# A change to a kernel

A Trainium2 kernel in Tile for eight cores. Each change is traced through the code before it is run; then its result is given, and at the end why.

## The inputs

From the reference program:

~~~python
D_MODEL = 1024
BATCH = 1
SEQ = 2048
DEPTH = 1
GRID_W = 64
CTX_LEN = 256
HEAD_DIM = 64
ATTN_WIDTH = D_MODEL // 2
N_Q_HEADS = ATTN_WIDTH // HEAD_DIM
N_KV_HEADS = N_Q_HEADS // 4
Q_PER_KV = N_Q_HEADS // N_KV_HEADS
KV_WIDTH = N_KV_HEADS * HEAD_DIM
WINDOW = 128
BLOCK = 128
ROPE_BASE = 10000.0
RWKV_WIDTH = D_MODEL // 2
RWKV_HEAD_DIM = 64
RWKV_HEADS = RWKV_WIDTH // RWKV_HEAD_DIM
DECAY_LORA = 32
ICLR_LORA = 32
GATE_LORA = 96
RWKV_IN_WIDTH = 3 * RWKV_WIDTH + DECAY_LORA + ICLR_LORA + GATE_LORA
SHORT_CONV = 3
N_BRANCHES = 2
IN_WIDTH = ATTN_WIDTH + 2 * KV_WIDTH + RWKV_IN_WIDTH + N_BRANCHES * D_MODEL
D_FF = 4 * D_MODEL
N_MOD = 6
NORM_EPS = 1e-6
LNX_EPS = 1e-5 * RWKV_HEAD_DIM
IN_SPLITS = [ATTN_WIDTH, ATTN_WIDTH + KV_WIDTH, ATTN_WIDTH + 2 * KV_WIDTH,
             ATTN_WIDTH + 2 * KV_WIDTH + RWKV_IN_WIDTH]
kernel_name = "hybrid_gqa_rwkv7_dit_block"
_drawn_inputs = setup_float32
def setup_float32(seed: int = 0) -> dict:
    key = jax.random.key(0)
    ks = iter(jax.random.split(key, 32))
    def nrm(shape, s):
        return jax.random.normal(next(ks), shape, jnp.float32) * s
    D = D_MODEL
    L = DEPTH
    conv_base = jnp.asarray([0.25, 1.0, 0.25], jnp.float32)[None, :, None]
    return {
        "x": nrm((BATCH, SEQ, D), 1.0),
        "c": nrm((BATCH, D), 1.0),
        "ctx": nrm((BATCH, CTX_LEN, D), 1.0),
        "c_ctx": nrm((D,), 1.0),
        "w_ada": nrm((L, D, N_MOD * D), 0.5 * D ** -0.5),
        "b_ada": nrm((L, N_MOD * D), 0.02),
        "norm1_g": 1.0 + nrm((L, D), 0.05),
        "w_in": nrm((L, D, IN_WIDTH), D ** -0.5),
        "sink": nrm((L, N_Q_HEADS), 0.5),
        "conv_w": conv_base + nrm((L, SHORT_CONV, RWKV_IN_WIDTH), 0.05),
        "decay_w0": nrm((L, 2, RWKV_WIDTH), 0.5),
        "decay_w2": nrm((L, 2, DECAY_LORA, RWKV_WIDTH), DECAY_LORA ** -0.5),
        "iclr_a0": nrm((L, 2, RWKV_WIDTH), 0.5),
        "iclr_a2": nrm((L, 2, ICLR_LORA, RWKV_WIDTH), ICLR_LORA ** -0.5),
        "gate_g2": nrm((L, GATE_LORA, RWKV_WIDTH), GATE_LORA ** -0.5),
        "k_k": 1.0 + nrm((L, RWKV_WIDTH), 0.1),
        "k_a": 1.0 + nrm((L, RWKV_WIDTH), 0.1),
        "r_k": nrm((L, RWKV_HEADS, RWKV_HEAD_DIM), 0.1),
        "lnx_w": 1.0 + nrm((L, RWKV_WIDTH), 0.05),
        "lnx_b": nrm((L, RWKV_WIDTH), 0.02),
        "w_branch_attn": nrm((L, ATTN_WIDTH, D), ATTN_WIDTH ** -0.5),
        "w_branch_rwkv": nrm((L, RWKV_WIDTH, D), RWKV_WIDTH ** -0.5),
        "w_out": nrm((L, D, D), D ** -0.5),
        "norm2_g": 1.0 + nrm((L, D), 0.05),
        "w_mlp_up": nrm((L, D, D_FF), D ** -0.5),
        "w_mlp_down": nrm((L, D_FF, D), D_FF ** -0.5),
        "norm_f_g": 1.0 + nrm((D,), 0.05),
    }
def setup_float32(seed=0):
    import zlib
    import numpy as np
    out = dict(_drawn_inputs(seed))
    spreads = {}
    factors = {'ctx': 5.159,
     'norm1_g': 3.713,
     'sink': 8.0,
     'decay_w0': 3.491,
     'decay_w2': 3.727,
     'k_k': 200.0,
     'k_a': 3.036,
     'lnx_w': 64.0,
     'lnx_b': 200.0,
     'norm2_g': 8.0}
    for name, (base, spread) in spreads.items():
        noise = np.random.default_rng([zlib.crc32(name.encode()), seed]).standard_normal(out[name].shape)
        drawn = base * np.exp(spread * noise) if base else spread * noise
        out[name] = jnp.asarray(drawn.astype(out[name].dtype))
    for name, factor in factors.items():
        out[name] = (out[name] * factor).astype(out[name].dtype)
    return out
def setup_inputs():
    return {k: jnp.asarray(v).astype(jnp.bfloat16) for k, v in setup_float32(0).items()}
~~~

## The kernel

This version passes the check below. Parts that the changes do not touch are left out, as marked.

~~~python
import numpy as np
import concourse.bass as bass
from concourse import mybir
from concourse.kernels.custom_comms.mesh import tile_mesh_allgather_device, tile_mesh_alltoall_device
F32 = mybir.dt.float32
BF = mybir.dt.bfloat16
ALU = mybir.AluOpType
AF = mybir.ActivationFunctionType
AXX = mybir.AxisListType.X
PSUM = bass.MemoryType.PSUM
GRP = [list(range(8))]
ALL8 = ("core_a", "core_b", "hbm")
C0 = 19.4
DEC = float(np.exp(-0.5) / 2)
NEG = -30000.0
STAG = 3
def input_shard_spec():
    return {
        "x": (None, ALL8, None),
        "ctx": (None, ALL8, None),
        "decay_w0": (None, None, ALL8),
        "decay_w2": (None, None, None, ALL8),
# ... lines 23 to 30 left out
def _bf16(a):
    import ml_dtypes
    return np.ascontiguousarray(np.asarray(a, np.float32).astype(ml_dtypes.bfloat16))
def _consts():
    i = np.arange(128)
    ident = np.eye(128, dtype=np.float32)
    J, I = i[:, None], i[None, :]
# ... lines 38 to 40 left out
    m1 = np.concatenate([mf, mr], 0)
# ... lines 42 to 76 left out
def _nbytes(shape, dt):
    n = 4 if dt == F32 else 2
    for s in shape[1:]:
        n *= s
    return n
def kernel(tc, ins, outs):
    nc = tc.nc
    out = outs[0]
    TS, TT, STT = nc.vector.tensor_scalar, nc.vector.tensor_tensor, nc.vector.scalar_tensor_tensor
    PTT, PTS = nc.gpsimd.tensor_tensor, nc.gpsimd.tensor_scalar
    MM, TR = nc.tensor.matmul, nc.tensor.transpose
    ACT = nc.scalar.activation
    ld = nc.sync.dma_start
    g = nc.gpsimd.dma_start
    VC = nc.vector.tensor_copy
    def AC(out, in_):
        nc.scalar.copy(out=out, in_=in_)
# ... lines 94 to 98 left out
    P = tc.alloc_tile_pool(name="persist", bufs=1)
    A = tc.alloc_tile_pool(name="arena", bufs=1)
    def pt(shape, dt, name):
        return P.tile(shape, dt, name=name)
    hs = [slice(0, 64), slice(64, 128)]
    class Reg:
        def __init__(self, start_kb):
            self.o = int(start_kb * 1024)
        def __call__(self, shape, dt, name, bufs=1):
            n = (_nbytes(shape, dt) + 31) // 32 * 32
            o = self.o
            self.o += n * bufs
            def make():
                return A.tile(shape, dt, name=name, tag=name, bufs=bufs, offset=o)
            return make
    def one(reg, shape, dt, name):
        return reg(shape, dt, name)()
# ... lines 116 to 120 left out
    PR = one(rX, [32, 128], BF, "PR")
# ... lines 122 to 128 left out
    xnTB = one(rH, [128, 8, 128], BF, "xnTB")
    halo = one(rH, [128, 8, 256], BF, "halo")
    mallA = one(rH, [2, 8, 2, 128], BF, "mallA")
    rZ = Reg(160)
    wada = one(rZ, [128, 8, 6, 128], BF, "wada")
    rZ.o += 8192
    mrow = one(rZ, [2, 6, 128], BF, "mrow")
# ... lines 136 to 139 left out
    K = pt([128, cpacked.shape[1]], BF, "K")
    ko = [0]
    def kc(n):
        ko[0] += n
        return K[:, ko[0] - n : ko[0]]
# ... lines 145 to 148 left out
    PN = one(rX, [8, 128], BF, "PN")
    nc.vector.memset(PR[:], 0.0)
    ld(out=xt[:, 0], in_=xv[0])
    ld(out=xc[:], in_=ins["ctx"][0])
    ld(out=xt[:, 1], in_=xv[1])
# ... lines 154 to 157 left out
    la(out=PN[:], in_=ins["norm1_g"][0].rearrange("(k p) -> k p", p=128))
    pid = nc.partition_id()
    wa = ins["w_ada"][0].rearrange("(p k) (j c) -> p k j c", k=8, j=6)
    for j in (0, 1):
        ld(out=wada[:, :, j], in_=wa[:, :, j, bass.ds(pid * 128, 128)])
    bview = ins["b_ada"][:].rearrange("o (j c) -> o j c", j=6)
    ld(out=bada[:], in_=bview[:, :, bass.ds(pid * 128, 128)])
    w_in = ins["w_in"][0].rearrange("(k p) n -> p k n", p=128)
    for j, o in enumerate((768, 768 + 512, 768 + 1024)):
        ld(out=wown[:, :, j * 64 : j * 64 + 64], in_=w_in[:, :, bass.ds(pid * 64 + o, 64)])
    nc.gpsimd.tensor_copy(out=wown[0:1, 0, 192:193], in_=xt[0:1, 1, 0:1])
    ld(out=wown[:, :, 192:256], in_=w_in[:, :, 2304:2368])
    nc.gpsimd.tensor_copy(out=PR[0:32, 0:128], in_=xt[0:32, 1, 0:128])
    ld(out=PR[0:1, :], in_=ins["decay_w0"][:].rearrange("o d c -> o (d c)"))
    ld(out=PR[1:2, :], in_=ins["iclr_a0"][:].rearrange("o d c -> o (d c)"))
    cw = ins["conv_w"][0]
    ld(out=PR[5:8, 0:64], in_=cw[:, bass.ds(pid * 64, 64)])
    ld(out=PR[5:8, 64:128], in_=cw[:, bass.ds(pid * 64 + 512, 64)])
    ld(out=PR[8:11, 0:64], in_=cw[:, bass.ds(pid * 64 + 1024, 64)])
    ld(out=PR[8:11, 64:128], in_=cw[:, 1536:1600])
    ld(out=PR[2:3, 0:64], in_=ins["k_k"][:, :])
    ld(out=PR[3:4, 0:64], in_=ins["k_a"][:, :])
    ld(out=PR[4:5, 0:64], in_=ins["r_k"][0])
    ld(out=PR[11:14, 0:96], in_=cw[:, 1600:1696])
    ld(out=PR[24:32, :], in_=ins["norm2_g"][0].rearrange("(k p) -> k p", p=128))
    zW = pt([128, 128], BF, "zW")
    aW = pt([128, 128], BF, "aW")
    nc.gpsimd.memset(zW[:], 0.0)
    nc.gpsimd.memset(aW[:], 0.0)
    for d in range(2):
        ld(out=zW[64:96, d * 64 : d * 64 + 64], in_=ins["decay_w2"][0, d])
        ld(out=aW[96:128, d * 64 : d * 64 + 64], in_=ins["iclr_a2"][0, d])
    ss = pt([128, 4], F32, "ss")
    nc.vector.memset(ss[:], 1.0)
    mhalf = pt([128, 4], F32, "mhalf")
    nc.gpsimd.memset(mhalf[:], -0.5)
    ones2 = pt([1, 2], BF, "ones2")
    nc.vector.memset(ones2[:], 1.0)
    rmask = pt([128, 512], F32, "rmask")
    nc.gpsimd.memset(rmask[:], 1.0)
    nc.gpsimd.memset(rmask[:].rearrange("p (t c) -> p t c", c=64)[:, :, 0:1], 0.0)
    rstd = pt([128, 4], F32, "rstd")
    ACT(out=ss[0:1, 3:4], in_=ss[0:1, 3:4], func=AF.Tanh)
    dcol = pt([128, 12], F32, "dcol")
    nc.gpsimd.memset(dcol[0:64, 6:7], C0)
    nc.gpsimd.memset(dcol[64:128, 6:7], -C0)
    nc.gpsimd.memset(dcol[0:64, 7:8], -C0)
    nc.gpsimd.memset(dcol[64:128, 7:8], C0)
    rkc = pt([128, 2], BF, "rkc")
    nc.gpsimd.memset(rkc[:, 1:2], 0.5)
    PS0 = tc.alloc_tile_pool(name="ps0", bufs=2, space=PSUM)
    STT(out=junk[:, 0], in0=xt[:, 0], scalar=1.0, in1=xt[:, 0], op0=ALU.mult, op1=ALU.mult, accum_out=ss[:, 0:1])
    ACT(out=junk[0:32, 1], in_=xc[:], func=AF.Square, accum_out=ss[0:32, 2:3])
    ACT(out=junk[:, 1], in_=xt[:, 1], func=AF.Square, accum_out=ss[:, 1:2])
    for a, b in ((0, 1), (2, 3), (1, 2)):
        PTS(out=rstd[:, a:b], in0=ss[:, a:b], scalar1=1.0 / 1024, scalar2=1e-6, op0=ALU.mult, op1=ALU.add)
        PTT(out=rstd[:, a:b], in0=rstd[:, a:b], in1=mhalf[:, a:b], op=ALU.pow)
    TS(out=xn[:, 0], in0=xt[:, 0], scalar1=rstd[:, 0:1], scalar2=None, op0=ALU.mult)
    TS(out=xcn[:], in0=xc[:], scalar1=rstd[0:32, 2:3], scalar2=None, op0=ALU.mult)
    def sendA(kt):
        pst = PS0.tile([128, 4, 160], BF, name="pstA", tag="pst")
# ... lines 219 to 224 left out
        if kt == 0:
            VC(out=xnTA[:, kt : kt + 4], in_=pst[:])
        else:
            nc.scalar.copy(out=xnTA[0:1, kt, 0:1], in_=mrow[0:1, 0, 0:1])
            AC(xnTA[:, kt : kt + 4], pst[:])
        tile_mesh_allgather_device(tc, hallA[kt // 4][:], xnTA[:, kt : kt + 4], "R p k n -> S p R k n", replica_groups=GRP, stream=f"h{kt // 4}")
    sendA(0)
    cbf = cb[:].rearrange("p j k -> p (j k)")
    ACT(out=th0[:], in_=cbf, func=AF.Tanh, scale=0.5)
    TS(out=th0[:], in0=th0[:], scalar1=0.5, scalar2=0.5, op0=ALU.mult, op1=ALU.add)
    TT(out=sc[:].rearrange("p j k -> p (j k)"), in0=th0[:], in1=cbf, op=ALU.mult)
    def modrows(pm, j0, j1):
        n = (j1 - j0) * 128
        MM(pm, lhsT=ones2[:], rhs=bada[:, j0:j1, :].rearrange("p j c -> p (j c)"), start=True, stop=False)
        for kt in range(8):
            MM(pm, lhsT=sc[:, :, kt], rhs=wada[:, kt, j0:j1, :], start=False, stop=kt == 7)
        AC(mrow[:, j0:j1, :].rearrange("p j c -> p (j c)"), pm)
    pm0 = PS0.tile([2, 512], F32, name="pm", tag="pm", bufs=1)
# ... lines 243 to 246 left out
    for kt in range(0, 8, 4):
        pst = PS0.tile([128, 4, 128], BF, name="pstB", tag="pst")
# ... lines 249 to 253 left out
    tile_mesh_allgather_device(tc, hallB[:], xnTB[:], "R p k n -> S p R k n", replica_groups=GRP, stream="h2")
    lnw = pt([128, 2, 4, 64], BF, "lnw")
    sinkb = pt([128, 8], BF, "sinkb")
    flg = pt([128, 2], F32, "flg")
# ... lines 258 to 261 left out
    pn = PS0.tile([128, 8], BF, name="pn", tag="pst")
# ... lines 263 to 266 left out
    pc = PS0.tile([128, 2, 8, 2], F32, name="pc", tag="pst")
# ... lines 268 to 273 left out
    def scalecol(jj, gc):
        for q in range(2):
            STT(out=mc[:, jj, :, q], in0=mc[:, jj, :, q], scalar=1.0, in1=gc, op0=ALU.add, op1=ALU.mult)
    scalecol(1, cn1[:])
    pb = PS0.tile([128, 2, 2], F32, name="pb", tag="pst")
    for gr in range(2):
        for kt in range(8):
# ... lines 281 to 283 left out
    for kt in range(8):
        TS(out=wlat[:, kt], in0=wown[:, kt], scalar1=mc[:, 1, kt, 0:1], scalar2=None, op0=ALU.mult)
        ACT(out=wctx[:, kt], in_=wown[:, kt], func=AF.Copy, scale=mc[:, 1, kt, 1:2])
    PS0.release()
    SP_ = tc.alloc_tile_pool(name="pss", bufs=1, space=PSUM)
    AP_ = tc.alloc_tile_pool(name="psa", bufs=2, space=PSUM)
    M = tc.alloc_tile_pool(name="psm", bufs=4, space=PSUM)
    def mps(name, dt=F32, shape=None):
        return M.tile(shape or [128, 512], dt, name=name, tag="m")
    def aps(name, dt=F32, shape=None):
        return AP_.tile(shape or [128, 512], dt, name=name, tag="a")
    rU = Reg(0)
    uRK = one(rU, [128, 2308], BF, "uRK")
    uV = one(rU, [128, 2308], BF, "uV")
    rQ = Reg(36)
    hm = one(rQ, [128, 8, 768], BF, "hm")
    wqkv = one(rQ, [128, 8, 768], BF, "wqkv")
    whg = one(rQ, [128, 8, 96], BF, "whg")
    wgm = rQ([128, 8, 2, 128], BF, "wg", bufs=2)
    for u in (uRK, uV):
        nc.gpsimd.memset(u[:, 0:1], 0.0)
        nc.gpsimd.memset(u[:, 257:259], 0.0)
        nc.gpsimd.memset(u[:, 2307:2308], 0.0)
    def pjmm(pj, gr, which, q, k0, k1):
        n = 256 if which == "c" else 512
        for kt in range(k0, k1):
            if which == "c":
                rhs = hallA[kt // 4][:, :, kt % 4, 0:32]
            elif which == 0:
                rhs = hallA[kt // 4][:, 4 * q : 4 * q + 4, kt % 4, 32:160]
            else:
                rhs = hallB[:, 4 * q : 4 * q + 4, kt, :]
            MM(pj[:, 0:n], lhsT=(wctx if which == "c" else wlat)[:, kt, gr * 128 : gr * 128 + 128], rhs=rhs, start=kt == 0, stop=kt == 7)
    def pjout(pj, gr, which, q):
        u = (uRK, uV)[gr]
        if which == "c":
            dst, src, b = u[:, 1:257], pj[:, 0:256], bown[:, gr, 1:2]
        else:
            dst = u[:, 259:2307].rearrange("p (r t c) -> p r t c", r=8, t=2)[:, 4 * q : 4 * q + 4, which, :]
            src, b = pj[:].rearrange("p (r c) -> p r c", c=128), bown[:, gr, 0:1]
        if gr == 0:
            ACT(out=dst, in_=src, func=AF.Identity, bias=b)
        else:
            TS(out=dst, in0=src, scalar1=b, scalar2=None, op0=ALU.add)
    def proj(which, q):
        for gr in range(2):
            pj = mps("pj")
            pjmm(pj, gr, which, q, 0, 8)
            pjout(pj, gr, which, q)
    rK = Reg(70)
    KR = one(rK, [128, 36, 2, 64], BF, "KR")
    BE = one(rK, [128, 2304], BF, "BE")
    KH = one(rK, [128, 2304], BF, "KH")
    Bt = one(rK, [128, 2304], BF, "Bt")
    rW = Reg(9.25)
    wk = {}
    def wt(shape, dt, name, bufs=1, reg=rW):
        if name not in wk:
            wk[name] = reg(shape, dt, name, bufs=bufs)
        return wk[name]()
    n2s = pt([128, 36], F32, "n2s")
    bon = pt([128, 18], F32, "bon")
    Pst = pt([128, 36], F32, "Pst")
    rord = [3, 2, 1, 0] + list(range(35, 3, -1))
    rpos = {c: n for n, c in enumerate(rord)}
    v64 = lambda ap: ap.rearrange("p (t c) -> p t c", c=64)
    def prep(t0, n, uo):
        nt, tl = n // 64, t0 // 64
        s = slice(t0, t0 + n)
        def conv(d0, u):
            p = mps("pcv")
            for t in range(3):
                MM(p[:, 0:n], lhsT=dg[:, d0 + t], rhs=u[:, uo + t - 1 : uo + t - 1 + n], start=t == 0, stop=t == 2)
            return p
        pB = conv(6, uV)
        AC(out=Bt[:, s], in_=pB[:, 0:n])
        ACT(out=Bt[64:96, s], in_=pB[64:96, 0:n], func=AF.Tanh)
        pz = mps("pz")
        MM(pz[:, 0:n], lhsT=zW[:], rhs=Bt[:, s], start=True, stop=True)
        lw = wt([128, 512], F32, "lw", 2)
        ACT(out=lw[:, 0:n], in_=pz[:, 0:n], func=AF.Tanh, scale=0.5, bias=dcol[:, 0:1])
        pa = mps("pa")
        MM(pa[:, 0:n], lhsT=aW[:], rhs=Bt[:, s], start=True, stop=True)
        tha = wt([128, 512], BF, "tha", 2)
        ACT(out=tha[:, 0:n], in_=pa[:, 0:n], func=AF.Tanh, scale=0.5, bias=dcol[:, 1:2])
        U = wt([128, 512], F32, "U", 2)
        nc.gpsimd.memset(v64(U[64:128, 0:n])[:, :, 0:1], 0.0)
        TS(out=U[0:64, 0:n], in0=lw[0:64, 0:n], scalar1=-DEC, scalar2=-DEC, op0=ALU.mult, op1=ALU.add)
        TS(out=v64(U[64:128, 0:n])[:, :, 1:64], in0=v64(lw[64:128, 0:n])[:, :, 0:63], scalar1=DEC, scalar2=DEC, op0=ALU.mult, op1=ALU.add)
        nc.vector.tensor_tensor_scan(out=U[:, 0:n], data0=rmask[:, 0:n], data1=U[:, 0:n], initial=0.0, op0=ALU.mult, op1=ALU.add)
        TS(out=lw[:, 0:n], in0=lw[:, 0:n], scalar1=-DEC, scalar2=-DEC, op0=ALU.mult, op1=ALU.add)
        yield
        PTT(out=lw[:, 0:n], in0=U[:, 0:n], in1=lw[:, 0:n], op=ALU.subtract)
        er = wt([128, 512], BF, "er", 2)
        eb = wt([128, 512], BF, "eb", 2)
        ek = wt([128, 512], BF, "ek", 2)
        ACT(out=eb[:, 0:n], in_=U[:, 0:n], func=AF.Exp, scale=-1.0, bias=dcol[:, 7:8])
        ACT(out=er[:, 0:n], in_=U[:, 0:n], func=AF.Exp, bias=dcol[:, 6:7])
        fa = wt([128, 512], BF, "fa", 2)
        fb = wt([128, 512], BF, "fb", 2)
        TS(out=fa[:, 0:n], in0=tha[:, 0:n], scalar1=dcol[:, 3:4], scalar2=dcol[:, 4:5], op0=ALU.mult, op1=ALU.add)
        TS(out=fb[:, 0:n], in0=tha[:, 0:n], scalar1=dcol[:, 5:6], scalar2=dcol[:, 5:6], op0=ALU.mult, op1=ALU.add)
        yield
        pM3 = conv(3, uRK)
        SQ = wt([128, 512], BF, "SQ", 2)
        ACT(out=SQ[:, 0:n], in_=pM3[:, 0:n], func=AF.Square, scale=dcol[:, 2:3])
        ACT(out=ek[:, 0:n], in_=lw[:, 0:n], func=AF.Exp, bias=dcol[:, 6:7])
        W = wt([128, 512], BF, "W", 2)
        TT(out=W[:, 0:n], in0=pM3[:, 0:n], in1=eb[:, 0:n], op=ALU.mult)
        STT(out=KR[:, tl : tl + nt, 0, :], in0=v64(pM3[:, 0:n]), scalar=dcol[:, 2:3], in1=v64(ek[:, 0:n]), op0=ALU.mult, op1=ALU.mult)
        pM1 = conv(0, uRK)
        TT(out=KR[:, tl : tl + nt, 1, :], in0=v64(pM1[:, 0:n]), in1=v64(er[:, 0:n]), op=ALU.mult)
        yield
        PTT(out=BE[:, s], in0=W[:, 0:n], in1=fb[:, 0:n], op=ALU.mult)
        TT(out=KH[:, s], in0=W[:, 0:n], in1=fa[:, 0:n], op=ALU.mult)
        pn2 = mps("pn2", shape=[128, 32])
        for t in range(nt):
            for h in range(2):
                MM(pn2[h * 64 : h * 64 + 64, t : t + 1], lhsT=SQ[:, t * 64 : t * 64 + 64], rhs=rkc[:, 1:2], start=True, stop=True)
        TS(out=n2s[:, tl : tl + nt], in0=pn2[:, 0:nt], scalar1=1e-24 / 65536, scalar2=None, op0=ALU.max)
        nc.vector.reciprocal(out=n2s[:, tl : tl + nt], in_=n2s[:, tl : tl + nt])
        ACT(out=Pst[0:64, tl : tl + nt], in_=v64(U[:, 0:n])[0:64, :, 63], func=AF.Exp)
        Pt = wt([128, 8], F32, "Pt", 2)
        ACT(out=Pt[64:128, 0:nt], in_=v64(lw[:, 0:n])[64:128, :, 63], func=AF.Exp, scale=-1.0)
        for c in range(nt):
            m = rpos[tl + c]
            if m > 0:
                nc.gpsimd.tensor_copy(out=Pst[64:128, m - 1 : m], in_=Pt[64:128, c : c + 1])
        yield
        if t0 >= 256:
            RKF = wt([128, 512], BF, "RKF", 2)
            PTT(out=v64(RKF[:, 0:n]), in0=KR[:, tl : tl + nt, 1, :], in1=v64(KH[:, s]), op=ALU.mult)
            pbo = mps("pbo", shape=[128, 32])
            for t in range(nt // 2):
                MM(pbo[:, t : t + 1], lhsT=RKF[:, t * 128 : t * 128 + 128], rhs=rkc[:, 0:1], start=True, stop=True)
            VC(out=bon[:, tl // 2 : tl // 2 + nt // 2], in_=pbo[:, 0 : nt // 2])
        yield
    GR = [(0, 256, 1)] + [(256 + 512 * q, 512, 259 + 512 * q) for q in range(4)]
    first = [(aps("pj"), gr, "c", 0) for gr in range(2)] + [(mps("pj"), gr, 0, q) for q in range(2) for gr in range(2)]
    for k0 in (0, 4):
        for j in first:
            pjmm(*j, k0, k0 + 4)
            if k0:
                pjout(*j)
    pp = aps("pp", BF, [128, 1024])
    TR(pp[:, 0:32], PR[:], ident[0:32, 0:32])
    VC(out=cols[:], in_=pp[:, 0:32])
    VC(out=cols[64:128, 2:5], in_=pp[0:64, 2:5])
    TS(out=dcol[:, 0:2], in0=cols[:, 0:2], scalar1=0.5, scalar2=None, op0=ALU.mult)
    TS(out=dcol[:, 2:3], in0=cols[:, 2:3], scalar1=1.0 / 256, scalar2=None, op0=ALU.mult)
    TS(out=dcol[:, 3:4], in0=cols[:, 3:4], scalar1=0.5, scalar2=None, op0=ALU.mult)
    TS(out=dcol[:, 4:5], in0=cols[:, 3:4], scalar1=-0.5, scalar2=1.0, op0=ALU.mult, op1=ALU.add)
    TS(out=dcol[:, 5:6], in0=cols[:, 2:3], scalar1=-1.0 / 512, scalar2=None, op0=ALU.mult)
    VC(out=rkc[:, 0:1], in_=cols[:, 4:5])
    dg = pt([128, 9, 128], BF, "dg")
    for t in range(3):
        TS(out=dg[:, t], in0=eyer, scalar1=cols[:, 5 + t : 6 + t], scalar2=None, op0=ALU.mult)
        TS(out=dg[:, 3 + t], in0=eyek, scalar1=cols[:, 5 + t : 6 + t], scalar2=None, op0=ALU.mult)
        TS(out=dg[:, 6 + t], in0=ident, scalar1=cols[:, 8 + t : 9 + t], scalar2=None, op0=ALU.mult)
    proj(1, 0)
    pc0 = prep(*GR[0])
    next(pc0)
    next(pc0)
    proj(1, 1)
    for _ in pc0:
        pass
    def gate(ap):
        nc.gpsimd.tensor_copy(out=ap, in_=hallB[0:1, 0, 0, 0:1])
    wqd = wqkv[:, :, 0:512].rearrange("p k (j g c) -> p k j g c", g=2, j=4)
    wqs = w_in[:, :, 0:512].rearrange("p k (g j c) -> p k g j c", g=2, j=4)
    gate(wada[0:1, 0, 2, 0:1])
    gate(wqkv[0:1, 0, 512:513])
    gate(whg[0:1, 0, 0:1])
    gate(cs[0:1, 0, 0:1])
    for j in range(1, 4):
        gate(wada[0:1, 0, 2 + j, 0:1])
    for j in range(4):
        for gk in range(2):
            gate(wqd[0:1, 0, j, gk, 0:1])
    ld(out=halo[:, :, 0:128], in_=hallB[:, bass.ds((pid + 7) % 8, 1), :, :].rearrange("p o k n -> p (o k) n"))
    for i in range(2):
        ld(out=halo[:, 4 * i : 4 * i + 4, 128:256], in_=hallA[i][:, bass.ds((pid + 1) % 8, 1), :, 32:160].rearrange("p o k n -> p (o k) n"))
    for j in range(2, 6):
        ld(out=wada[:, :, j], in_=wa[:, :, j, bass.ds(pid * 128, 128)])
    ld(out=wqkv[:, :, 512:768], in_=w_in[:, :, 512:768])
    ld(out=cs[:], in_=d_cs[:, :, bass.ds(pid * 256, 512)])
    for j in range(4):
        for gk in range(2):
            ld(out=wqd[:, :, j, gk, :], in_=wqs[:, :, gk, j, :])
    ld(out=edge[:], in_=d_edge[bass.ds(pid, 1)].rearrange("o p b f -> p (o b) f"))
    ld(out=sinkb[:], in_=ins["sink"][0].partition_broadcast(128))
    ld(out=whg[:], in_=w_in[:, :, 2368:2464])
    ld(out=flg[:], in_=d_flags[:, bass.ds(pid, 1), :].rearrange("p o f -> p (o f)"))
    ld(out=gg2[:], in_=ins["gate_g2"][0])
    ld(out=lnw[:, 0, 0, :], in_=ins["lnx_w"][0].partition_broadcast(128))
    ld(out=lnw[:, 1, 0, :], in_=ins["lnx_b"][0].partition_broadcast(128))
    for w in (1, 2):
        nc.gpsimd.tensor_copy(out=lnw[:, :, w : 2 * w, :], in_=lnw[:, :, 0:w, :])
    for kt in range(8):
        s1, h1 = mc[:, 1, kt, 0:1], mc[:, 0, kt, 0:1]
        TS(out=hm[:, kt, 128:256], in0=xnTA[:, kt, 32:160], scalar1=s1, scalar2=h1, op0=ALU.mult, op1=ALU.add)
        TS(out=hm[:, kt, 256:384], in0=xnTB[:, kt], scalar1=s1, scalar2=h1, op0=ALU.mult, op1=ALU.add)
        TS(out=hm[:, kt, 512:768].rearrange("p (r n) -> p r n", n=32), in0=hallA[kt // 4][:, :, kt % 4, 0:32], scalar1=mc[:, 1, kt, 1:2], scalar2=mc[:, 0, kt, 1:2], op0=ALU.mult, op1=ALU.add)
        PTS(out=hm[:, kt, 0:128], in0=halo[:, kt, 0:128], scalar1=s1, scalar2=h1, op0=ALU.mult, op1=ALU.add)
        PTS(out=hm[:, kt, 384:512], in0=halo[:, kt, 128:256], scalar1=s1, scalar2=h1, op0=ALU.mult, op1=ALU.add)
    xr = pt([128, 4, 512], BF, "xr")
    g1 = pt([128, 1024], BF, "g1")
    g2 = pt([128, 512], BF, "g2")
    def modrest():
        pm = aps("pm2")
        modrows(pm[0:2, :], 2, 6)
        mallB = one(Reg(164), [2, 8, 4, 128], BF, "mallB")
        tile_mesh_allgather_device(tc, mallB[:].rearrange("p r j c -> p r (j c)"), mrow[:, 2:6, :].rearrange("p j c -> p (j c)"), "R p c -> S p R c", replica_groups=GRP, stream="m")
        pc = aps("pc2", shape=[128, 2, 8, 2])
        for jj, j in enumerate((1, 2)):
            for r in range(8):
                MM(pc[:, jj, r, :], lhsT=mallB[:, r, j, :], rhs=ident[0:2, 0:2], start=True, stop=True)
        VC(out=mc[:, 2:4], in_=pc[:])
        scalecol(3, cols[:, 24:32])
        for hf in range(2):
            pg = aps("pg")
            MM(pg[:], lhsT=sel[0:2, :], rhs=mallB[:, hf * 4 : hf * 4 + 4, 0, :], start=True, stop=True)
            ACT(out=g1[:, hf * 512 : hf * 512 + 512], in_=pg[:], func=AF.Copy, scale=0.5)
        pg = aps("pg")
        for hf in range(2):
            MM(pg[hs[hf]], lhsT=sel[0:2, 0:64], rhs=mallB[:, hf * 4 : hf * 4 + 4, 3, :], start=True, stop=True)
        AC(g2[:], pg[:])
    rS = Reg(92.5)
    rW2 = Reg(128.5)
    rT = Reg(173.5)
    rT2 = Reg(125.5)
    late = {}
    def w2(shape, dt, name):
        if name not in late:
            late[name] = one(rW2, shape, dt, name)
        return late[name]
    def st_(shape, dt, name, bufs):
        return wt(shape, dt, name, bufs, rS)
    def at_(shape, dt, name, bufs):
        return wt(shape, dt, name, bufs, rT)
    v4 = lambda ap: ap.rearrange("p (c n) -> p c n", c=4)
    def solve(u, par):
        MTN = w2([128, 36, 128], BF, "MTN")
        YK = w2([128, 2048], BF, "YK")
        Y0 = w2([128, 16, 64], BF, "Y0")
        BV = w2([128, 16, 64], BF, "BV")
        lat = u > 0
        n = 128 if lat else 64
        ca = 4 * u
        cs64 = lambda c: slice((ca + c) * 64, (ca + c) * 64 + 64)
        ev = (lambda out, in_: VC(out=out, in_=in_)) if par else (lambda out, in_: AC(out, in_))
        ev2 = (lambda out, in_: AC(out, in_)) if par else (lambda out, in_: VC(out=out, in_=in_))
        SC = st_([128, 4, 256], BF, "SC", 4)
        TK = st_([128, 4, 320], BF, "TK", 4)
# ... lines 538 to 551 left out
        for c in range(4):
            for kk in range(3):
                for d in range(2):
                    src = KR[hs[d], ca + c, 0, :] if kk == 0 else (KH if kk == 1 else BE)[hs[d], cs64(c)]
                    TR(pT[hs[d], c, kk * 64 : kk * 64 + 64], src, ident[hs[d], hs[d]])
        for b in range(2):
            pv = pss[b][:].rearrange("p (c n) -> p c n", c=2)
            for c in (2 * b, 2 * b + 1):
                STT(out=SC[:, c, 0:n], in0=pv[:, c % 2, 0:n], scalar=n2s[:, ca + c : ca + c + 1], in1=mask2[:, 0:n], op0=ALU.mult, op1=ALU.mult)
            TT(out=SC[:, 2 * b : 2 * b + 2, 128 : 128 + n], in0=pv[:, :, 128 : 128 + n], in1=mask2.rearrange("p (c n) -> p c n", c=2)[:, :, 128 : 128 + n], op=ALU.mult)
        AC(out=TK[:, :, 64:256], in_=pT[:])
        VC(out=TK[:, :, 256:320], in_=pV[:])
        for c in range(4):
            TS(out=TK[:, c, 192:256], in0=TK[:, c, 192:256], scalar1=n2s[:, ca + c : ca + c + 1], scalar2=None, op0=ALU.mult)
        TTt = st_([128, 256], BF, "TTt", 9)
        PTT(out=v4(TTt[:]), in0=SC[:, :, 0:64], in1=v4(id4), op=ALU.add)
        yield
        pA = mps("pA", BF, [128, 256])
# ... lines 570 to 573 left out
        for c in range(4):
            for d in range(2):
                MM(pbv[hs[d], c * 64 : c * 64 + 64], lhsT=SC[hs[d], c, 128:192], rhs=TK[hs[d], c, 256:320], start=True, stop=True)
        Am = st_([128, 256], BF, "Am", 3)
        ev(Am[:], pA[:])
        ev2(TK[:, :, 0:64], v4(pbv[:, 0:256]))
        yield
        Pm = [Am[:, c * 64 : c * 64 + 64] for c in range(4)]
        PTm = [SC[:, c, 0:64] for c in range(4)]
        def tstep(Tb, Tm, Pp):
# ... lines 584 to 591 left out
            if par:
                TT(out=Tn[:], in0=p[:, 0:256], in1=Tb[:], op=ALU.add)
            else:
                AC(Tn[:], p[:, 0:256])
            return Tn
        for lvl in range(4):
# ... lines 598 to 603 left out
                        MM(pw[hs[d], 256 + c * 64 : 320 + c * 64], lhsT=Pm[c][hs[d]], rhs=PTm[c][hs[d]], start=True, stop=True)
            if lvl > 0:
                TTt = tstep(TTt, TTt, Pm)
            PW = st_([128, 512], BF, "PW", 6)
            w = 512 if lvl < 3 else 256
            AC(PW[:, 0:w], pw[:, 0:w])
            Pm = [PW[:, c * 64 : c * 64 + 64] for c in range(4)]
            PTm = [PW[:, 256 + c * 64 : 320 + c * 64] for c in range(4)]
            yield
        T3 = TTt
        for _ in range(3):
            TTt = tstep(T3, TTt, Pm)
            yield
        pz = mps("pzz")
        for c in range(4):
            for d in range(2):
                MM(pz[hs[d], c * 128 : c * 128 + 128], lhsT=TTt[hs[d], c * 64 : c * 64 + 64], rhs=TK[hs[d], c, 0:128], start=True, stop=True)
        Z = st_([128, 4, 128], BF, "Z", 3)
        ev(Z[:], v4(pz[:]))
        yield
        po = mps("po")
        for c in range(4):
            for d in range(2):
                o = po[hs[d], c * 128 : c * 128 + 64]
                MM(o, lhsT=ident[hs[d], hs[d]], rhs=ident[hs[d], hs[d]], start=True, stop=False)
                MM(o, lhsT=Z[hs[d], c, 64:128], rhs=TK[hs[d], c, 192:256], start=False, stop=True)
            for d in range(2):
                o = po[hs[d], c * 128 + 64 : c * 128 + 128]
                MM(o, lhsT=TK[hs[d], c, 192:256], rhs=Z[hs[d], c, 0:64], start=True, stop=False)
                MM(o, lhsT=TK[hs[d], c, 128:192], rhs=TK[hs[d], c, 256:320], start=False, stop=True)
        ev2(MTN[:, ca : ca + 4], v4(po[:]))
        if lat:
            i0 = 2 * (u - 1)
            py = mps("py")
            for c in range(4):
                for d in range(2):
                    o = py[hs[d], c * 64 : c * 64 + 64]
                    MM(o, lhsT=ident[hs[d], hs[d]], rhs=KR[hs[d], ca + c, 1, :], start=True, stop=False)
                    MM(o, lhsT=Z[hs[d], c, 64:128], rhs=SC[hs[d], c, 64:128], start=False, stop=True)
            for c in range(4):
                o = py[hs[c % 2], 256 + (c // 2) * 64 : 320 + (c // 2) * 64]
                MM(o, lhsT=SC[:, c, 192:256], rhs=TK[:, c, 256:320], start=True, stop=False)
                MM(o, lhsT=SC[:, c, 64:128], rhs=Z[:, c, 0:64], start=False, stop=True)
            ev(YK[:, (u - 1) * 256 : u * 256], py[:, 0:256])
            ev(Y0[:, i0 : i0 + 2].rearrange("p t c -> p (t c)"), py[:, 256:384])
            for d in range(2):
                nc.gpsimd.tensor_copy(out=BV[hs[d], i0 : i0 + 2], in_=TK[hs[d], d:4:2, 256:320])
            for t in range(2):
                PTS(out=BV[:, i0 + t], in0=BV[:, i0 + t], scalar1=bon[:, i0 + t + 2 : i0 + t + 3], scalar2=None, op0=ALU.mult)
            PTT(out=BV[:, i0 : i0 + 2], in0=BV[:, i0 : i0 + 2], in1=lnw[:, 1, 0:2], op=ALU.add)
        yield
    def scan(n):
        GY = w2([128, 36, 64], BF, "GY")
        Gs = w2([128, 36, 64], BF, "Gs")
        MTN = late["MTN"]
        if n == 0:
            nc.vector.memset(Gs[:, 0], 0.0)
        f, r = n, rord[n]
        if n < 35:
            ps = mps("pscan")
            for d, c in ((0, f), (1, r)):
                MM(ps[hs[d], 0:64], lhsT=ident[hs[d], hs[d]], rhs=MTN[hs[d], c, 64:128], start=True, stop=False)
            for d, c in ((0, f), (1, r)):
                MM(ps[hs[d], 0:64], lhsT=MTN[hs[d], c, 0:64], rhs=Gs[hs[d], n], start=False, stop=True)
            TS(out=Gs[:, n + 1], in0=ps[:, 0:64], scalar1=Pst[:, n : n + 1], scalar2=None, op0=ALU.mult)
        if f >= 4:
            nc.gpsimd.tensor_copy(out=GY[0:64, f], in_=Gs[0:64, n])
            nc.gpsimd.tensor_copy(out=GY[64:128, r], in_=Gs[64:128, n])
    def yout(ua):
        YK, GY, Y0, BV = late["YK"], late["GY"], late["Y0"], late["BV"]
        ysend = w2([128, 8, 2, 64], BF, "ysend")
        us = (ua, 9 - ua)
        ps = mps("pyo", shape=[128, 4, 64])
        for q, u in enumerate(us):
            i0 = 2 * (u - 1)
            MM(ps[:, 2 * q : 2 * q + 2], lhsT=ident, rhs=Y0[:, i0 : i0 + 2], start=q == 0, stop=False)
        for q, u in enumerate(us):
            for c in range(4):
                MM(ps[hs[c % 2], 2 * q + c // 2], lhsT=YK[:, (u - 1) * 256 + c * 64 : (u - 1) * 256 + c * 64 + 64], rhs=GY[:, 4 * u + c], start=False, stop=q == 1 and c >= 2)
        st = at_([128, 4, 6], F32, "st", 2)
        mv = at_([128, 4, 4], F32, "mv", 2)
        for t in range(4):
            nc.vector.bn_stats(out=st[:, t], in_=ps[:, t])
        for t in range(4):
            nc.vector.bn_aggr(out=mv[:, t, 0:2], in_=st[:, t])
        TS(out=mv[:, :, 2], in0=mv[:, :, 1], scalar1=64e-5, scalar2=None, op0=ALU.add)
        PTT(out=mv[:, :, 3], in0=mv[:, :, 2], in1=mhalf[:], op=ALU.pow)
        yn = at_([128, 4, 64], BF, "yn", 1)
        for t in range(4):
            TS(out=yn[:, t], in0=ps[:, t], scalar1=mv[:, t, 0:1], scalar2=mv[:, t, 3:4], op0=ALU.subtract, op1=ALU.mult)
        TT(out=yn[:], in0=yn[:], in1=lnw[:, 0], op=ALU.mult)
        for q, u in enumerate(us):
            TT(out=ysend[:, u - 1], in0=yn[:, 2 * q : 2 * q + 2], in1=BV[:, 2 * (u - 1) : 2 * u], op=ALU.add)
    qT = w2([128, 4, 256], BF, "qT")
    kT = w2([128, 768], BF, "kT")
    vT = w2([128, 6, 128], BF, "vT")
    yaT = w2([128, 4, 256], BF, "yaT")
    def background():
        def rope(dst, src, c0, n):
            ps = aps("prope")
            MM(ps[:, 0:n], lhsT=rot, rhs=src, start=True, stop=True)
            t1 = wt([128, 512], BF, "rp1", 1, rT2)
            t2 = wt([128, 512], BF, "rp2", 1, rT2)
            TT(out=t2[:, 0:n], in0=ps[:, 0:n], in1=cs[:, 1, c0 : c0 + n], op=ALU.mult)
            PTT(out=t1[:, 0:n], in0=src, in1=cs[:, 0, c0 : c0 + n], op=ALU.mult)
            PTT(out=dst, in0=t1[:, 0:n], in1=t2[:, 0:n], op=ALU.add)
        pk = aps("pk")
        for kt in range(8):
            MM(pk[:], lhsT=wqkv[:, kt, 512:640], rhs=hm[:, kt, 0:512], start=kt == 0, stop=kt == 7)
        kraw = at_([128, 512], BF, "kraw", 1)
        AC(out=kraw[:], in_=pk[:])
        yield
        pk = aps("pk2")
        for kt in range(8):
            MM(pk[:, 0:256], lhsT=wqkv[:, kt, 512:640], rhs=hm[:, kt, 512:768], start=kt == 0, stop=kt == 7)
        AC(out=kT[:, 512:768], in_=pk[:, 0:256])
        rope(kT[:, 0:512], kraw[:], 0, 512)
        yield
        for b in range(6):
            pv = aps("pv")
            for kt in range(8):
                MM(pv[:, 0:128], lhsT=hm[:, kt, b * 128 : b * 128 + 128], rhs=wqkv[:, kt, 640:768], start=kt == 0, stop=kt == 7)
            AC(out=vT[:, b], in_=pv[:, 0:128])
            if b % 2:
                yield
        for j in range(4):
            pq = aps("pq")
            for kt in range(8):
                MM(pq[:, 0:256], lhsT=wqkv[:, kt, j * 128 : j * 128 + 128], rhs=hm[:, kt, 128:384], start=kt == 0, stop=kt == 7)
            qraw = at_([128, 256], BF, "qraw", 2)
            ACT(out=qraw[:], in_=pq[:, 0:256], func=AF.Copy, scale=0.125)
            yield
            rope(qT[:, j], qraw[:], 128, 256)
# ... lines 737 to 740 left out
        for kt in range(8):
            MM(phg[0:96, 0:258], lhsT=whg[:, kt], rhs=hm[:, kt, 127:385], start=kt == 0, stop=kt == 7)
        uhg = at_([96, 258], F32, "uhg", 1)
        AC(out=uhg[:], in_=phg[0:96, 0:258])
        PTS(out=uhg[:, 0:1], in0=uhg[:, 0:1], scalar1=flg[0:96, 0:1], scalar2=None, op0=ALU.mult)
        PTS(out=uhg[:, 257:258], in0=uhg[:, 257:258], scalar1=flg[0:96, 1:2], scalar2=None, op0=ALU.mult)
        chg = at_([96, 256], F32, "chg", 1)
        TS(out=chg[:], in0=uhg[:, 0:256], scalar1=cols[0:96, 11:12], scalar2=None, op0=ALU.mult)
        for t in (1, 2):
            STT(out=chg[:], in0=uhg[:, t : t + 256], scalar=cols[0:96, 11 + t : 12 + t], in1=chg[:], op0=ALU.mult, op1=ALU.add)
        ACT(out=chg[:], in_=chg[:], func=AF.Tanh, scale=0.5)
        sg = at_([96, 256], BF, "sg", 1)
        TS(out=sg[:], in0=chg[:], scalar1=0.5, scalar2=0.5, op0=ALU.mult, op1=ALU.add)
# ... lines 754 to 762 left out
        def loadg(mo):
            wg = wgm()
            for a in range(2):
                ld(out=wg[:, :, a, :], in_=wgl[:, :, a, mo, :])
            return wg
        wgs = []
        def gatemm(mo):
            wg = wgs[mo]
            pg = aps("pgl")
            for a in range(2):
                for kt in range(8):
                    MM(pg[:, a * 256 : a * 256 + 256], lhsT=wg[:, kt, a, :], rhs=hm[:, kt, 128:384], start=kt == 0, stop=kt == 7)
                    if kt == 3:
                        yield
                if a == 0:
                    yield
            thas[mo] = at_([128, 256], BF, "tha_", 2)
            ACT(out=thas[mo][:], in_=pg[:, 0:256], func=AF.Tanh, scale=0.5)
            ACT(out=thg[:, mo], in_=pg[:, 256:512], func=AF.Tanh, scale=0.5)
            if mo + 2 < 8:
                wgs.append(loadg(mo + 2))
        def scores(b, j, gk):
# ... lines 785 to 788 left out
            ps = SP_.tile([128, 1024], F32, name="pS", tag="s")
# ... lines 790 to 796 left out
            Pm = at_([128, 640], BF, "Pm", 2)
            ACT(out=Pm[:], in_=ps[:, 0:640], func=AF.Exp, bias=mx[:, 1:2], accum_out=mx[:, 2:3])
            ACT(out=mx[:, 3:4], in_=sinkb[:, hq : hq + 1], func=AF.Exp, bias=mx[:, 1:2])
            TT(out=mx[:, 2:3], in0=mx[:, 2:3], in1=mx[:, 3:4], op=ALU.add)
            nc.vector.reciprocal(out=mx[:, 2:3], in_=mx[:, 2:3])
            TS(out=Pm[:], in0=Pm[:], scalar1=mx[:, 2:3], scalar2=None, op0=ALU.mult)
            return Pm
        def ptrans(Pm, gk):
            pP = aps("pP", BF, [128, 640])
            for kb in range(5):
                TR(pP[:, kb * 128 : kb * 128 + 128], Pm[:, kb * 128 : kb * 128 + 128], ident)
            PTt = at_([128, 640], BF, "PTt", 2)
            AC(out=PTt[:], in_=pP[:])
            return PTt
        def pvmm(PTt, b, j, gk):
            r = hs[gk]
            po_ = aps("pav")
            for kb in range(5):
                vb = b + kb if kb < 3 else 4 + kb - 3
                MM(po_[:, 0:128], lhsT=vT[:, vb, :], rhs=PTt[:, kb * 128 : kb * 128 + 128], start=kb == 0, stop=kb == 4)
            VC(out=yaT[r, j, b * 128 : b * 128 + 128], in_=po_[r, 0:128])
# ... lines 818 to 839 left out
        for mo in range(8):
# ... lines 841 to 844 left out
            for j in range(4):
                MM(pma[:, 0:256], lhsT=wba[:, j, mo * 128 : mo * 128 + 128], rhs=yaT[:, j], start=j == 0, stop=j == 3)
            STT(out=mA[:, mo], in0=thas[mo][:], scalar=1.0, in1=pma[:, 0:256], op0=ALU.add, op1=ALU.mult)
            yield
    bg = background()
    bgdone = [False]
    def stepbg(k=1):
        for _ in range(k):
            if next(bg, "end") == "end":
                bgdone[0] = True
                return
    solved = set()
    state = {"n": 0, "y": []}
    def scans(k):
        for _ in range(k):
            n = state["n"]
            if n < 36 and n // 4 in solved and rord[n] // 4 in solved:
                scan(n)
                for u in range(1, 5):
                    if 39 - 4 * u == n:
                        state["y"].append(u)
                state["n"] += 1
    def youts():
        if state["y"]:
            yout(state["y"].pop(0))
    preps = [(g, prep(*GR[g])) for g in (1, 4, 2, 3)]
    running, ready = [], {0}
    ugroup = {u: (0 if u == 0 else (u + 1) // 2) for u in range(9)}
    order = [0, 1, 8, 2, 7, 3, 6, 4, 5]
    active = []
# ... lines 875 to 877 left out
    while order or active:
# ... lines 879 to 882 left out
        for gi, q in running:
            if next(q, "end") == "end":
                ready.add(gi)
            else:
                nxt.append((gi, q))
        running = nxt
        if not preps and not running and not loaded:
# ... lines 890 to 900 left out
            for hf in range(2):
                nc.gpsimd.tensor_copy(out=xr[hf * 64 : hf * 64 + 1, 0, 0:1], in_=wo[hf * 64 : hf * 64 + 1, 0, 0:1])
            for hf in range(2):
                ld(out=xr[hf * 64 : hf * 64 + 64], in_=ins["x"][0].rearrange("(p t) c -> t p c", t=64)[:, :, hf * 512 : hf * 512 + 512])
# ... lines 905 to 909 left out
        for u, q in active:
            if next(q, "end") == "end":
                solved.add(u)
            else:
                nxt.append((u, q))
        active = nxt
# ... lines 916 to 921 left out
    while state["n"] < 36 or state["y"] or wsc:
# ... lines 923 to 927 left out
        if wsc and state["n"] >= 20:
            kt, hf = wsc.pop(0)
            c = slice(hf * 512, hf * 512 + 512)
            PTT(out=wo[:, kt, c], in0=wo[:, kt, c], in1=g1[:, c], op=ALU.mult)
    ysend = late["ysend"]
    yrecv = one(Reg(126), [128, 8, 2, 64], BF, "yrecv")
# ... lines 934 to 939 left out
    for f8 in range(8):
        wu = one(rC1 if f8 < 4 else rC2, [128, 8, 512], BF, f"wu{f8}")
        nc.gpsimd.tensor_copy(out=wu[0:1, 0, 0:1], in_=yrecv[0:1, 0, 0, 0:1])
        ld(out=wu[:], in_=wup[:, :, f8 * 512 : f8 * 512 + 512])
# ... lines 944 to 961 left out
    def rnorm(src, i, mh):
        jk = jkt()
        ACT(out=jk[:], in_=src, func=AF.Square, accum_out=ssh[:, i : i + 1])
        pf = SP_.tile([128, 512], F32, name="pf", tag="s")
        MM(pf[:, 0:1], lhsT=fold[:], rhs=ssh[:, i : i + 1], start=True, stop=True)
        TS(out=rs[:, i : i + 1], in0=pf[:, 0:1], scalar1=1.0 / 1024, scalar2=1e-6, op0=ALU.mult, op1=ALU.add)
        PTT(out=rs[:, i + 8 : i + 9], in0=rs[:, i : i + 1], in1=mh, op=ALU.pow)
        return rs[:, i + 8 : i + 9]
# ... lines 970 to 972 left out
        py = mps("pyr", BF)
# ... lines 974 to 988 left out
    def outproj(p):
        pw = mps("pwo")
        for kt in range(8):
            for hf in range(2):
                MM(pw[hs[hf]], lhsT=mT[:, kt, tk64(p)], rhs=wo[:, kt, hf * 512 : hf * 512 + 512], start=kt == 0, stop=kt == 7)
        TT(out=x1[:, p], in0=pw[:], in1=xr[:, p], op=ALU.add)
        r = rnorm(x1[:, p], p, mhalf[:, 0:1])
        xns[p] = xn2t()
        ACT(out=xns[p][:], in_=x1[:, p], func=AF.Copy, scale=r)
    def norm2T(p):
        pT = mps("pT2", BF, [128, 4, 128])
        for cc in range(4):
            TR(pT[:, cc], xns[p][:, cc * 128 : cc * 128 + 128], ident)
        for cc in range(4):
            for hf in range(2):
                kt = 4 * hf + cc
                o, i = h2T[:, kt, tk64(p)], pT[:, cc, hs[hf]]
                if cc % 2:
                    ACT(out=o, in_=i, func=AF.Identity, scale=mc[:, 3, kt, 0:1], bias=mc[:, 2, kt, 0:1])
                else:
                    TS(out=o, in0=i, scalar1=mc[:, 3, kt, 0:1], scalar2=mc[:, 2, kt, 0:1], op0=ALU.mult, op1=ALU.add)
# ... lines 1010 to 1043 left out
        ld(out=gF[hs[hf]], in_=ins["norm_f_g"][hf * 512 : hf * 512 + 512].partition_broadcast(64))
# ... lines 1045 to 1050 left out
        ld(out=wd[:], in_=wdn[:, 2 * f2 : 2 * f2 + 2])
# ... lines 1052 to 1073 left out
        STT(out=of[:], in0=x1[:, p], scalar=r, in1=gF[:], op0=ALU.mult, op1=ALU.mult)
# ... lines 1075 to 1084 left out
~~~

## The check

Each version is built for the chip and then run in the instruction-level simulator with its race detector on. The run must end, and the outputs must be finite and agree with the reference within bounds. A version can fail by a data race, a semaphore race, a deadlock, NaN or inf, wrong values, a read of memory that it has not written, or a refusal by the build. The simulator fills memory that was never written with NaN and refuses most reads of bytes that still belong to an earlier tile. Tile gives a tile its slot at its first write; tiles of one tag take their slots in the order in which the code first writes them, while other ready work may be reordered; a deadlock over slots is found when the kernel is built.

## Change 1, to the kernel above

~~~diff
--- before.py
+++ after.py
@@ -403,12 +403,10 @@
         TS(out=n2s[:, tl : tl + nt], in0=pn2[:, 0:nt], scalar1=1e-24 / 65536, scalar2=None, op0=ALU.max)
         nc.vector.reciprocal(out=n2s[:, tl : tl + nt], in_=n2s[:, tl : tl + nt])
         ACT(out=Pst[0:64, tl : tl + nt], in_=v64(U[:, 0:n])[0:64, :, 63], func=AF.Exp)
-        Pt = wt([128, 8], F32, "Pt", 2)
-        ACT(out=Pt[64:128, 0:nt], in_=v64(lw[:, 0:n])[64:128, :, 63], func=AF.Exp, scale=-1.0)
-        for c in range(nt):
-            m = rpos[tl + c]
-            if m > 0:
-                nc.gpsimd.tensor_copy(out=Pst[64:128, m - 1 : m], in_=Pt[64:128, c : c + 1])
+        m1 = rpos[tl] - 1
+        m0 = m1 - nt + 1
+        lo = 1 if m0 < 0 else 0
+        ACT(out=Pst[64:128, m0 + lo : m1 + 1], in_=v64(lw[:, 0:n])[64:128, ::-1, 63][:, lo:], func=AF.Exp, scale=-1.0)
         yield
         if t0 >= 256:
             RKF = wt([128, 512], BF, "RKF", 2)
@@ -451,25 +449,24 @@
         nc.gpsimd.tensor_copy(out=ap, in_=hallB[0:1, 0, 0, 0:1])
     wqd = wqkv[:, :, 0:512].rearrange("p k (j g c) -> p k j g c", g=2, j=4)
     wqs = w_in[:, :, 0:512].rearrange("p k (g j c) -> p k g j c", g=2, j=4)
-    gate(wada[0:1, 0, 2, 0:1])
     gate(wqkv[0:1, 0, 512:513])
-    gate(whg[0:1, 0, 0:1])
     gate(cs[0:1, 0, 0:1])
-    for j in range(1, 4):
-        gate(wada[0:1, 0, 2 + j, 0:1])
     for j in range(4):
         for gk in range(2):
             gate(wqd[0:1, 0, j, gk, 0:1])
+    for j in range(4):
+        nc.gpsimd.tensor_copy(out=wada[0:1, 0, 2 + j, 0:1], in_=halo[0:1, 0, 128 * (j // 2) : 128 * (j // 2) + 1])
+    nc.gpsimd.tensor_copy(out=whg[0:1, 0, 0:1], in_=halo[0:1, 0, 128:129])
     ld(out=halo[:, :, 0:128], in_=hallB[:, bass.ds((pid + 7) % 8, 1), :, :].rearrange("p o k n -> p (o k) n"))
     for i in range(2):
         ld(out=halo[:, 4 * i : 4 * i + 4, 128:256], in_=hallA[i][:, bass.ds((pid + 1) % 8, 1), :, 32:160].rearrange("p o k n -> p (o k) n"))
-    for j in range(2, 6):
-        ld(out=wada[:, :, j], in_=wa[:, :, j, bass.ds(pid * 128, 128)])
     ld(out=wqkv[:, :, 512:768], in_=w_in[:, :, 512:768])
     ld(out=cs[:], in_=d_cs[:, :, bass.ds(pid * 256, 512)])
     for j in range(4):
         for gk in range(2):
             ld(out=wqd[:, :, j, gk, :], in_=wqs[:, :, gk, j, :])
+    for j in range(2, 6):
+        ld(out=wada[:, :, j], in_=wa[:, :, j, bass.ds(pid * 128, 128)])
     ld(out=edge[:], in_=d_edge[bass.ds(pid, 1)].rearrange("o p b f -> p (o b) f"))
     ld(out=sinkb[:], in_=ins["sink"][0].partition_broadcast(128))
     ld(out=whg[:], in_=w_in[:, :, 2368:2464])
@@ -479,12 +476,13 @@
     ld(out=lnw[:, 1, 0, :], in_=ins["lnx_b"][0].partition_broadcast(128))
     for w in (1, 2):
         nc.gpsimd.tensor_copy(out=lnw[:, :, w : 2 * w, :], in_=lnw[:, :, 0:w, :])
+    nc.gpsimd.tensor_copy(out=hm[0:1, 7, 0:1], in_=uV[0:1, 2306:2307])
     for kt in range(8):
         s1, h1 = mc[:, 1, kt, 0:1], mc[:, 0, kt, 0:1]
         TS(out=hm[:, kt, 128:256], in0=xnTA[:, kt, 32:160], scalar1=s1, scalar2=h1, op0=ALU.mult, op1=ALU.add)
         TS(out=hm[:, kt, 256:384], in0=xnTB[:, kt], scalar1=s1, scalar2=h1, op0=ALU.mult, op1=ALU.add)
         TS(out=hm[:, kt, 512:768].rearrange("p (r n) -> p r n", n=32), in0=hallA[kt // 4][:, :, kt % 4, 0:32], scalar1=mc[:, 1, kt, 1:2], scalar2=mc[:, 0, kt, 1:2], op0=ALU.mult, op1=ALU.add)
-        PTS(out=hm[:, kt, 0:128], in0=halo[:, kt, 0:128], scalar1=s1, scalar2=h1, op0=ALU.mult, op1=ALU.add)
+        ACT(out=hm[:, kt, 0:128], in_=halo[:, kt, 0:128], func=AF.Identity, scale=s1, bias=h1)
         PTS(out=hm[:, kt, 384:512], in0=halo[:, kt, 128:256], scalar1=s1, scalar2=h1, op0=ALU.mult, op1=ALU.add)
     xr = pt([128, 4, 512], BF, "xr")
     g1 = pt([128, 1024], BF, "g1")
@@ -646,11 +644,9 @@
                 MM(o, lhsT=SC[:, c, 64:128], rhs=Z[:, c, 0:64], start=False, stop=True)
             ev(YK[:, (u - 1) * 256 : u * 256], py[:, 0:256])
             ev(Y0[:, i0 : i0 + 2].rearrange("p t c -> p (t c)"), py[:, 256:384])
-            for d in range(2):
-                nc.gpsimd.tensor_copy(out=BV[hs[d], i0 : i0 + 2], in_=TK[hs[d], d:4:2, 256:320])
             for t in range(2):
-                PTS(out=BV[:, i0 + t], in0=BV[:, i0 + t], scalar1=bon[:, i0 + t + 2 : i0 + t + 3], scalar2=None, op0=ALU.mult)
-            PTT(out=BV[:, i0 : i0 + 2], in0=BV[:, i0 : i0 + 2], in1=lnw[:, 1, 0:2], op=ALU.add)
+                for d in range(2):
+                    STT(out=BV[hs[d], i0 + t], in0=TK[hs[d], 2 * t + d, 256:320], scalar=bon[hs[d], i0 + t + 2 : i0 + t + 3], in1=lnw[hs[d], 1, 0], op0=ALU.mult, op1=ALU.add)
         yield
     def scan(n):
         GY = w2([128, 36, 64], BF, "GY")
~~~

### Trace

1. The diff, hunk by hunk.
   - prep: tag `Pt` (arena register `rW`) and its gpsimd copies go. One ACT now writes `Pst[64:128, m0 + lo : m1 + 1]` from a reversed view of `lw`.
   - Gates: the `wada` (4) and `whg` (1) gates change source from `hallB` to `halo[0:1, 0, 0:1]` and `halo[0:1, 0, 128:129]`. The `wada` loads move behind the `wqd` loads.
   - hm: a gpsimd copy `hm[0:1, 7, 0:1]` from `uV[0:1, 2306:2307]` is added. Columns 0:128 of each `kt` move from gpsimd to ACT.
   - solve: the `BV` copy, scale and add become four STT per unit on the vector engine.
   - No PSUM tile, pool or hand-written semaphore changes.

2. Pst indices. `rord` is 3,2,1,0,35,...,4, so `rpos[c]` is 3-c for c<4 and 39-c otherwise.
   - First group, `tl`=0, `nt`=4: `m1` = 3-1 = 2, `m0` = -1, `lo` = 1. The output is columns 0:3. The reversed chunks 3,2,1,0 lose the first and leave 2,1,0; the old columns `rpos-1` are 0,1,2. These match, and chunk 3 (m=0) is skipped as before.
   - `tl`=4, `nt`=8: `m1` = 34, `m0` = 27, reversed chunks 11..4. Chunk 11 has `rpos` 28, so column 27.
   - Middle, `tl`=12: `m1` = 26, `m0` = 19; chunk 19 goes to column 19.
   - Last, `tl`=28: `m1` = 10, `m0` = 3; chunk 35 has `rpos` 4, so column 3.
   - Columns 0..34 of the lower half are written once each. Column 35 is not, and `if n < 35` keeps `scan` away from it. The counts agree.

3. Is the reversed operand legal? It has 64 partitions from 64 and one free dim stepping -64 fp32 elements, starting at chunk nt-1, element 63. The Trainium skill's SBUF page takes partitions from dim 0 and treats later dims as element steps, and it reports a VectorE read with a backwards step; for ScalarE it does not say. All addresses stay inside `lw`, from element 64*nt-1 down to 63. Whether the slice syntax accepts `::-1` cannot be settled from the printed lines; it stays a small risk.

4. Does dropping `Pt` move anything onto a live tile? `wt` hands out offsets in first-call order from 9.25 KiB: `lw` 4096, `tha` 2048, `U` 4096, then `er`, `eb`, `ek`, `fa`, `fb`, `SQ`, `W` at 2048 each. That sums to 24576 bytes. `RKF` followed `Pt` (2 x 32 bytes) and now starts 64 bytes lower, at 33.25 KiB, ending at 35.25 KiB. `rQ` starts at 36 KiB. No new overlap.

5. `Pst` readers: `scan` reads `Pst[:, n : n + 1]`. The writer stays at the same place in the generator, before the same `yield`, so the traced order of write and read is the same per column. Tile derives the ACT-to-DVE dependency. The old waits between gpsimd and ACT through `Pt` vanish along with both of their ends.

6. `BV`. Old: `TK[hs[d], d:4:2, 256:320]` put chunk 2t+d at row t, multiplied by `bon[..., i0 + t + 2]`, and added `lnw[:, 1, 0:2]`. New: `TK[hs[d], 2 * t + d, 256:320]` times the same `bon` column plus `lnw[hs[d], 1, 0]`. For t=0: d=0 chunk 0, d=1 chunk 1; for t=1: chunks 2 and 3. Copies 0 and 1 of `lnw` are equal because `lnw[:, :, w : 2 * w, :]` is filled from `0:w`. All operands start at partition 0 or 64 together, so the two SBUF inputs share a start quadrant and the cross-quadrant hang does not arise. Each operand is [64, 64], with a [64, 1] scalar. The values match, with one rounding instead of three.

7. The `hm` gate reads `uV` element 2306. `proj(1, 1)` writes `dst = u[:, 259:2307]`, with r=4..7, which=1; r=7, t=1, c=127 lands at 259 + 2047 = 2306. That write is traced earlier, so the byte is defined. The gated element `hm[0:1, 7, 0:1]` is overwritten by the ACT at kt=7. ACT's `scale=s1, bias=h1` is the form `norm2T` already uses with `mc` columns. It computes scale*in+bias, the same affine as the PTS. This hunk is sound.

8. `wada` and `whg` gates. The new lines are `nc.gpsimd.tensor_copy(out=wada[0:1, 0, 2 + j, 0:1], in_=halo[0:1, 0, 128 * (j // 2) : 128 * (j // 2) + 1])` for j=0..3 and `nc.gpsimd.tensor_copy(out=whg[0:1, 0, 0:1], in_=halo[0:1, 0, 128:129])`. Read columns by trip: j=0 and 1 read column 0; j=2 and 3 read column 128; `whg` reads column 128.
   Who writes those bytes before? The printed uses of `halo` are: the allocation `halo = one(rH, [128, 8, 256], BF, "halo")`; `ld(out=halo[:, :, 0:128], ...)`; the loop `ld(out=halo[:, 4 * i : 4 * i + 4, 128:256], ...)`; and the reads in the hm loop. In the new text all five copies stand before the first of these loads: the diff places the added lines directly above the context line `ld(out=halo[:, :, 0:128]`.

9. Could Tile order the copies after the load? Dependencies follow traced order: a read traced before a write becomes a write-after-read, so the halo loads would wait for the copies, the reverse of what a gate on loaded data needs. The copies have no producer. The tile gets its slot at its first write, and no write to `halo` is traced yet.

10. Could an earlier tile make the bytes valid? `halo` is its own arena tile with its own tag; `xnTB` and `mallA` sit beside it in `rH` at other offsets. Bytes left by any other tile would not count as `halo`'s; the read would meet never-written bytes or another tile's bytes. Could a left-out line write `halo` first? Left-out ranges between the allocation and the gates (136-139, 145-148, 154-157, 219-224, 243-246, 249-253, 258-261, 263-266, 268-273, 281-283) cannot be examined. Nothing printed hints at such a write, and the old version did not need one, since the loads themselves wait for `hallA` and `hallB`.

11. Downstream of those copies: the value put into `wada[0:1, 0, 2 + j, 0:1]` is overwritten by `ld(out=wada[:, :, j], ...)` and the `whg` value by its load. So no wrong number would reach the output; the fault is the read itself, on every schedule.

12. The moved `wada` loads: `modrest` reads `wada` through `modrows(pm, 2, 6)`, defined and called after them. The new order still writes before that read. `cs`, `wqkv` and `wqd` keep their `hallB` gates. Nothing further found.

13. Weighing: the index rewrites, the `BV` fusion and the hm gate close by arithmetic. The reversed slice is a lesser builder doubt. The certain-looking fault is the five `halo` reads traced before any printed write to `halo`. The forecast is a failure by reading unwritten memory. The remaining doubt is an unseen early write to `halo`, or the build rejecting the unplaced tile under another name.

Verdict before the run: it reads memory that it has not written, or goes out of bounds (chance of passing: 8 in 100).

### Result

The version read memory that it had not written, or went out of bounds.

~~~text
concourse.bass_interp.WorkerFailure: Worker process crashed during simulation: 1 (exit code 1), 2 (exit code 1), 3 (exit code 1), 4 (exit code 1), 5 (exit code 1), 6 (exit code 1), 7 (exit code 1), 8 (exit code 1)
Worker 1 raised RuntimeError: Attempt to read data for sbuf tensor halo_113 (id: 19) accessed memory that's uninitialized
(The other workers' errors are in this exception's `raised`, and on stderr.)
~~~

## Trying a fix

Step 8 already found this fault: halo_113 in the message is the tile halo, and the five gate copies read it before any load writes it. The gates on wada and whg must follow both groups of halo loads and still precede the loads that they gate.

~~~diff
--- before.py
+++ after.py
@@ -455,10 +455,10 @@
         for gk in range(2):
             gate(wqd[0:1, 0, j, gk, 0:1])
+    ld(out=halo[:, :, 0:128], in_=hallB[:, bass.ds((pid + 7) % 8, 1), :, :].rearrange("p o k n -> p (o k) n"))
+    for i in range(2):
+        ld(out=halo[:, 4 * i : 4 * i + 4, 128:256], in_=hallA[i][:, bass.ds((pid + 1) % 8, 1), :, 32:160].rearrange("p o k n -> p (o k) n"))
     for j in range(4):
         nc.gpsimd.tensor_copy(out=wada[0:1, 0, 2 + j, 0:1], in_=halo[0:1, 0, 128 * (j // 2) : 128 * (j // 2) + 1])
     nc.gpsimd.tensor_copy(out=whg[0:1, 0, 0:1], in_=halo[0:1, 0, 128:129])
-    ld(out=halo[:, :, 0:128], in_=hallB[:, bass.ds((pid + 7) % 8, 1), :, :].rearrange("p o k n -> p (o k) n"))
-    for i in range(2):
-        ld(out=halo[:, 4 * i : 4 * i + 4, 128:256], in_=hallA[i][:, bass.ds((pid + 1) % 8, 1), :, 32:160].rearrange("p o k n -> p (o k) n"))
     ld(out=wqkv[:, :, 512:768], in_=w_in[:, :, 512:768])
     ld(out=cs[:], in_=d_cs[:, :, bass.ds(pid * 256, 512)])
~~~

Columns 0 and 128 of halo are now loaded before the copies in program order, so Tile makes each copy wait for its load, and the wada and whg loads wait for the copies. No tile or byte of space is added. The first write of whg now follows that of halo, a small risk. The reversed read for Pst and the fused BV writes ran behind the fault and may hide a second one. A pass is likely. Chance of passing: 85 in 100.

The patched version passed the check.

The run confirms that the copies after their loads end the uninitialized read; it was not on a chip. This cures the fault: the gates now carry the wait that the change wanted, and no part of it is given up. The forecast's "ran behind the fault" does not hold in program order for the first `Pst` write: `for _ in pc0:` finishes that `prep` above the gates; the order in which the two ran is not shown. The run passed with the reversed read and fused `BV` in it, but tested neither alone.

## Why change 1 failed

The rule comes from the check: a copy's read of never-written SBUF bytes, as in these gates, fails, even where its value is later overwritten. Before the change these gates read `hallB`, which the allgather of `xnTB`, earlier in the code, fills, so they had a producer. On a chip the copied values would be overwritten by `ld(out=wada[:, :, j], ...)` and `ld(out=whg[:], ...)`, so the code suggests no wrong output, only lost pacing of those loads (not run).

The trace in hindsight. Step 8 decided it, and step 9 showed that Tile cannot turn that order round. One side remark is false: step 6 counts three roundings in the old `BV` path, but its copy from `TK` to `BV` is bf16 to bf16 and rounds nothing, so there were two; the forecast does not rest on it. Recounted: the `Pst` columns (0 to 2 for the first group, 27 to 34, 19 to 26 and 3 to 10 in the trips traced), the 24576 bytes before `RKF`, and index 2306 for the last element that `proj(1, 1)` writes in `uV`.

The result settles step 10's doubt over a left-out write to `halo`: none came first. Step 3's doubt on `::-1` is settled for the build and simulator, since the patched version keeps that line and passed; a simulator pass settles nothing for the chip.

To carry over. When a gating copy is given a new source buffer, check that the write filling that source stands earlier in the code than the copy; Tile orders a read only after writes already traced.
